# Reordering the GpSimd start-up: constant masks interleaved with the first low-half weight splits

A Trainium2 kernel in raw Bass, reviewed for correctness before it was run.

## The reference

~~~python
import jax, jax.numpy as jnp
from jax import lax
import numpy as np
D_MODEL = 1024
BATCH = 1
SEQ = 1024
DEPTH = 1
HEAD_DIM = 64
N_ATTN_HEADS = 8
N_KV_HEADS = 2
GQA_GROUP = N_ATTN_HEADS // N_KV_HEADS
ATTN_WIDTH = N_ATTN_HEADS * HEAD_DIM
KV_WIDTH = N_KV_HEADS * HEAD_DIM
N_RWKV_HEADS = 8
RWKV_WIDTH = N_RWKV_HEADS * HEAD_DIM
MIX_WIDTH = ATTN_WIDTH + RWKV_WIDTH
WINDOW = 128
BLOCK = 128
DECAY_LORA = 64
ICLR_LORA = 64
GATE_LORA = 128
RWKV_SHIFT_WIDTH = 3 * RWKV_WIDTH + DECAY_LORA + ICLR_LORA + GATE_LORA
IN_WIDTH = ATTN_WIDTH + 2 * KV_WIDTH + RWKV_SHIFT_WIDTH
D_FF = 4 * D_MODEL
RMS_EPS = 1e-6
GN_EPS = 64e-5
L2_EPS = 1e-12
NEG_INF = -1e30
kernel_name = 'hybrid_swa_sink_alibi_rwkv7_block'
def rms_norm(x, g):
    xf = x.astype(jnp.float32)
    y = xf * lax.rsqrt(jnp.mean(xf * xf, axis=-1, keepdims=True) + RMS_EPS)
    return (y * g.astype(jnp.float32)).astype(x.dtype)
def alibi_slopes():
    h = jnp.arange(1, N_ATTN_HEADS + 1, dtype=jnp.float32)
    return jnp.exp2(-8.0 * h / N_ATTN_HEADS)
def sliding_window_attention(q, k, v, sinks):
    B, T = q.shape[0], q.shape[1]
    nb = T // BLOCK
    qb = q.reshape(B, nb, BLOCK, N_KV_HEADS, GQA_GROUP, HEAD_DIM)
    def band(t):
        tp = jnp.pad(t, ((0, 0), (BLOCK, 0), (0, 0), (0, 0)))
        tp = tp.reshape(B, nb + 1, BLOCK, N_KV_HEADS, HEAD_DIM)
        return jnp.concatenate([tp[:, :-1], tp[:, 1:]], axis=2)
    kb, vb = band(k), band(v)
    s = jnp.einsum('bnqkgd,bnskd->bnkgqs', qb, kb).astype(jnp.float32) * (HEAD_DIM ** -0.5)
    qi = jnp.arange(BLOCK)[:, None]
    kj = jnp.arange(2 * BLOCK)[None, :]
    dist = qi - kj + BLOCK
    bias = -alibi_slopes().reshape(N_KV_HEADS, GQA_GROUP, 1, 1) * dist.astype(jnp.float32)
    key_pos = jnp.arange(nb)[:, None] * BLOCK + jnp.arange(2 * BLOCK)[None, :] - BLOCK
    valid = ((dist >= 0) & (dist < WINDOW))[None] & (key_pos >= 0)[:, None, :]
    s = jnp.where(valid[None, :, None, None], s + bias, NEG_INF)
    sink = sinks.astype(jnp.float32).reshape(1, 1, N_KV_HEADS, GQA_GROUP, 1, 1)
    m = jnp.maximum(jnp.max(s, axis=-1, keepdims=True), sink)
    e = jnp.exp(s - m)
    p = e / (jnp.sum(e, axis=-1, keepdims=True) + jnp.exp(sink - m))
    o = jnp.einsum('bnkgqs,bnskd->bnqkgd', p.astype(vb.dtype), vb)
    return o.reshape(B, T, ATTN_WIDTH)
def rwkv7_recurrence(r, w, k, v, a, b):
    B, _, H, N = r.shape
    def step(S, inp):
        rt, wt, kt, vt, at, bt = inp
        sa = jnp.einsum('bhij,bhj->bhi', S, at)
        S = S * wt[:, :, None, :] + sa[..., None] * bt[:, :, None, :] + vt[..., None] * kt[:, :, None, :]
        return S, jnp.einsum('bhij,bhj->bhi', S, rt)
    xs = tuple(jnp.moveaxis(t, 1, 0) for t in (r, w, k, v, a, b))
    S0 = jnp.zeros((B, H, N, N), jnp.float32)
    _, y = lax.scan(step, S0, xs)
    return jnp.moveaxis(y, 0, 1)
def rwkv7_time_mix(xr, xk, xv, xw, xa, xg, w0, w2, a0, a2, g2, k_k, k_a, r_k, ln_w, ln_b):
    out_dtype = xr.dtype
    f = lambda t: t.astype(jnp.float32)
    xr, xk, xv, xw, xa, xg = f(xr), f(xk), f(xv), f(xw), f(xa), f(xg)
    B, T, _ = xr.shape
    heads = lambda t: t.reshape(B, T, N_RWKV_HEADS, HEAD_DIM)
    w_log = -jax.nn.softplus(-(f(w0) + jnp.tanh(xw) @ f(w2))) - 0.5
    decay = jnp.exp(-jnp.exp(w_log))
    a = jax.nn.sigmoid(f(a0) + xa @ f(a2))
    g = jax.nn.sigmoid(xg) @ f(g2)
    kk = heads(xk * f(k_k))
    kk = kk / jnp.maximum(jnp.sqrt(jnp.sum(kk * kk, axis=-1, keepdims=True)), L2_EPS)
    k = xk * (1.0 + (a - 1.0) * f(k_a))
    r_h, k_h, v_h, a_h = heads(xr), heads(k), heads(xv), heads(a)
    y = rwkv7_recurrence(r_h, heads(decay), k_h, v_h, -kk, kk * a_h)
    mu = jnp.mean(y, axis=-1, keepdims=True)
    var = jnp.mean(jnp.square(y - mu), axis=-1, keepdims=True)
    y = ((y - mu) * lax.rsqrt(var + GN_EPS)).reshape(B, T, RWKV_WIDTH) * f(ln_w) + f(ln_b)
    bonus = jnp.sum(r_h * k_h * f(r_k).reshape(N_RWKV_HEADS, HEAD_DIM), axis=-1, keepdims=True) * v_h
    y = (y + bonus.reshape(B, T, RWKV_WIDTH)) * g
    return y.astype(out_dtype)
def setup_inputs(seed: int = 0) -> dict:
    key = jax.random.key(seed)
    ks = jax.random.split(key, 20)
    f32 = jnp.float32
    L = DEPTH
    def nrm(k, shape, scale):
        return jax.random.normal(k, shape, f32) * scale
    return {
        'x': nrm(ks[0], (BATCH, SEQ, D_MODEL), 1.0),
        'attn_norm_g': 1.0 + nrm(ks[1], (L, D_MODEL), 0.02),
        'w_in': nrm(ks[2], (L, D_MODEL, IN_WIDTH), D_MODEL ** -0.5),
        'attn_sinks': nrm(ks[3], (L, N_ATTN_HEADS), 1.0),
        'rwkv_mu': jax.random.uniform(ks[4], (L, RWKV_SHIFT_WIDTH), f32),
        'w0': jax.random.uniform(ks[5], (L, RWKV_WIDTH), f32, -4.0, 0.0),
        'w2': nrm(ks[6], (L, DECAY_LORA, RWKV_WIDTH), 0.5 * DECAY_LORA ** -0.5),
        'a0': nrm(ks[7], (L, RWKV_WIDTH), 0.1),
        'a2': nrm(ks[8], (L, ICLR_LORA, RWKV_WIDTH), ICLR_LORA ** -0.5),
        'g2': nrm(ks[9], (L, GATE_LORA, RWKV_WIDTH), GATE_LORA ** -0.5),
        'k_k': 0.85 + nrm(ks[10], (L, RWKV_WIDTH), 0.02),
        'k_a': 1.0 + nrm(ks[11], (L, RWKV_WIDTH), 0.02),
        'r_k': nrm(ks[12], (L, RWKV_WIDTH), 0.1),
        'ln_x_w': 1.0 + nrm(ks[13], (L, RWKV_WIDTH), 0.02),
        'ln_x_b': nrm(ks[14], (L, RWKV_WIDTH), 0.02),
        'w_out': nrm(ks[15], (L, MIX_WIDTH, D_MODEL), MIX_WIDTH ** -0.5),
        'mlp_norm_g': 1.0 + nrm(ks[16], (L, D_MODEL), 0.02),
        'w_up': nrm(ks[17], (L, D_MODEL, D_FF), D_MODEL ** -0.5),
        'w_down': nrm(ks[18], (L, D_FF, D_MODEL), D_FF ** -0.5),
        'final_norm_g': 1.0 + nrm(ks[19], (D_MODEL,), 0.02),
    }
def reference(x, attn_norm_g, w_in, attn_sinks, rwkv_mu, w0, w2, a0, a2, g2, k_k, k_a, r_k,
              ln_x_w, ln_x_b, w_out, mlp_norm_g, w_up, w_down, final_norm_g):
    B, T, _ = x.shape
    c1 = ATTN_WIDTH
    c2 = c1 + KV_WIDTH
    c3 = c2 + KV_WIDTH
    r1 = RWKV_WIDTH
    r2 = 2 * RWKV_WIDTH
    r3 = 3 * RWKV_WIDTH
    r4 = r3 + DECAY_LORA
    r5 = r4 + ICLR_LORA
    for l in range(DEPTH):
        h = rms_norm(x, attn_norm_g[l])
        z = h @ w_in[l]
        q = z[..., :c1].reshape(B, T, N_ATTN_HEADS, HEAD_DIM)
        ka = z[..., c1:c2].reshape(B, T, N_KV_HEADS, HEAD_DIM)
        va = z[..., c2:c3].reshape(B, T, N_KV_HEADS, HEAD_DIM)
        attn_out = sliding_window_attention(q, ka, va, attn_sinks[l])
        zr = z[..., c3:]
        zr_prev = jnp.pad(zr, ((0, 0), (1, 0), (0, 0)))[:, :-1]
        zs = zr + (zr_prev - zr) * rwkv_mu[l]
        rwkv_out = rwkv7_time_mix(zs[..., :r1], zs[..., r1:r2], zs[..., r2:r3],
                                  zs[..., r3:r4], zs[..., r4:r5], zs[..., r5:],
                                  w0[l], w2[l], a0[l], a2[l], g2[l], k_k[l], k_a[l], r_k[l],
                                  ln_x_w[l], ln_x_b[l])
        x = x + jnp.concatenate([attn_out, rwkv_out], axis=-1) @ w_out[l]
        h = rms_norm(x, mlp_norm_g[l])
        x = x + jnp.square(jax.nn.relu(h @ w_up[l])) @ w_down[l]
    return rms_norm(x, final_norm_g)
_drawn_inputs = setup_inputs
def setup_inputs(seed=0):
    import zlib
    import numpy as np
    out = dict(_drawn_inputs(seed))
    spreads = {}
    factors = {'attn_norm_g': 3.44,
     'w2': 3.881,
     'a0': 3.799,
     'k_k': 200.0,
     'k_a': 6.749,
     'ln_x_w': 196.383,
     'ln_x_b': 200.0,
     'mlp_norm_g': 15.977,
     'final_norm_g': 23.154,
     'attn_sinks': 64.0}
    for name, (base, spread) in spreads.items():
        noise = np.random.default_rng([zlib.crc32(name.encode()), seed]).standard_normal(out[name].shape)
        drawn = base * np.exp(spread * noise) if base else spread * noise
        out[name] = __import__('jax').numpy.asarray(drawn.astype(out[name].dtype))
    for name, factor in factors.items():
        out[name] = (out[name] * factor).astype(out[name].dtype)
    return out
~~~

## The kernel before

This version passed the check below.

Parts that the change does not touch are left out, as marked.

~~~python
from contextlib import ExitStack
import math
import concourse.bass as bass
from concourse import mybir
F32 = mybir.dt.float32
F32R = mybir.dt.float32r
ALU = mybir.AluOpType
ACT = mybir.ActivationFunctionType
AX = mybir.AxisListType
P = 128
SEQ = 1024
D = 1024
KT = D // P
HEAD = 64
HEADS = 8
KV = 2
PAIRS = HEADS // 2
CHUNK = 64
TILES = SEQ // P
CHUNKS = P // CHUNK
HALF = 512
D_FF = 4 * D
Q0, K0, V0, R0 = 0, 4, 5, 6
RK0, RV0, RWA, RG = 10, 14, 18, 19
N_IN = 20
N_SHIFT = N_IN - R0
N_OUT = 8
GROUPS = 4
UNITS = N_IN + N_OUT + GROUPS * 16
RMS_EPS = 1e-6
GN_EPS = 64e-5
L2_EPS = 1e-12
LOG_DECAY = math.exp(-0.5)
SCALE = HEAD ** -0.5
FAR = 1.0e32
LEVELS = CHUNK.bit_length() - 1
C_MU, C_W0, C_A0, C_KK, C_KA, C_RK = 0, 14, 18, 22, 26, 30
C_G1, C_G2, N_VEC = 34, 42, 50
SCHEDULE = [
# ... lines 40 to 48 left out
AFTER = {"y2": 0, "z2": 1, "y3": 2, "z3": 3, "y4": 4, "z4": 5, "y5": 6, "wg": 7}
ORDER = []
# ... lines 51 to 56 left out
MAKES = {
# ... lines 58 to 73 left out
BANK = {name: b for makes in MAKES.values() for name, b in makes}
BANK_USES = {b: [(name, t) for step, t in ORDER for name, to in MAKES.get(step, ()) if to == b] for b in range(8)}
USE = {use: i for uses in BANK_USES.values() for i, use in enumerate(uses)}
READER = {
# ... lines 78 to 99 left out
def build(nc, x, w_all, vec, sinks, w2a2, g2, ln_w, ln_b, fin_g, out):
    with ExitStack() as ctx:
        def sb(name, shape, dt=F32):
            return ctx.enter_context(nc.sbuf_tensor(name, shape, dt))
# ... lines 104 to 108 left out
        BASE = -(-nc.sbuf_base // 64) * 64
        TOP = nc.sbuf_usable_end // 64 * 64
        KB4 = 4 * SEQ
        class Region:
            def __init__(self, base, end=TOP):
                self.at, self.end = base, end
            def __call__(self, name, shape, dt=F32):
# ... lines 116 to 122 left out
        W_AT = TOP - 4 * KB4
# ... lines 124 to 139 left out
        CONST_END = r.at
# ... lines 141 to 156 left out
        A_LV = r("A_LV", [P, 3, HEADS, HEAD])
# ... lines 158 to 173 left out
        LT = [r(f"LT{i}", block) for i in range(2)]
# ... lines 175 to 177 left out
        X = [r(f"X{i}", block) for i in range(2)]
        XT = [r(f"XT{i}", block) for i in range(2)]
        WG = r("WG", [P, HEADS, 2, HEAD])
        QT = A_LV[:, 2].rearrange("p h d -> p (h d)").rearrange("p (a t) -> p a t", t=P)
# ... lines 182 to 185 left out
        IY = LakT
# ... lines 187 to 220 left out
        ps = [ctx.enter_context(nc.psum_tensor(f"bank{i}", [P, 512], F32)) for i in range(8)]
        def sem(name):
            return ctx.enter_context(nc.semaphore(name))
# ... lines 224 to 236 left out
        NAMES = """tw gs gg xw0 aa0 xw1 aa1 xw2 aa2 cs dm dp dpe pm pe e1 e2 pc kx ksq ssm rn rnT kk t2 k2 at kka bt kt
# ... lines 238 to 251 left out
        MIX_UNITS = N_IN
        U_UP = N_IN + N_OUT
# ... lines 254 to 268 left out
        def slot(g, i):
            return 2 * (2 * (g // 2) + i) + g % 2
        def halves(ap, g):
            return ap[HEAD * g:HEAD * (g + 1)]
        def per_chunk(ap):
            return ap.rearrange("p a (c t) -> p (a c) t", c=CHUNKS)
        def spread(ap, n):
            return ap.unsqueeze(2).to_broadcast([P, ap.shape[1], n])
# ... lines 277 to 280 left out
        def run(steps):
            for step, t in ORDER:
                if step in steps:
                    steps[step](t)
        block_ = ctx.enter_context(nc.Block())
        @block_.sync
        def _(sp):
            sp.dma_start(vecs[:], vec).then_inc(consts_in, 16)
            def load_x(i):
                if i >= 2:
# ... lines 291 to 299 left out
            for dst, src in ((w2a2_s, w2a2), (g2_s, g2), (lnw_s, ln_w.to_broadcast([P, 512])),
                             (lnb_s, ln_b.to_broadcast([P, 512])), (sink_s, sinks.to_broadcast([P, HEADS]))):
                sp.dma_start(dst[:], src).then_inc(consts_in, 16)
            def load_w(i):
                for p in range(2):
                    sp.wait_ge(w_hi_ok, 2 * i + p - 1)
                    sp.wait_ge(w_lo_ok, 2 * i + p - 1)
                    sp.dma_start(w_raw[p][:], w_all[2 * i + p]).then_inc(w_in[p], 16)
            with sp.Fori(1, MIX_UNITS // 2 + 1) as i:
                load_w(i)
            sp.wait_ge(done["V_tok"], TILES)
            sp.wait_ge(done["gs"], TILES)
            for i in range(TILES):
                if i >= 2:
                    wait_full(sp, "res_b", i - 2)
                sp.dma_start(xs3[i % 2][:], xv[:, i, :]).then_inc(x_in[i % 2], 16)
            with sp.Fori(MIX_UNITS // 2 + 1, UNITS // 2) as i:
                load_w(i)
            sp.wait_ge(proj_full, 2 * UNITS)
# ... lines 319 to 324 left out
        def _(act):
            def A(o, i, f=ACT.Copy, **kw):
                return nc.scalar.activation(o, i, f, **kw)
            def need(name, n):
                if n > 0:
                    act.wait_ge(done[name], n)
            def split_w(m, p, first=False):
                n = 2 * m + p
                act.wait_ge(w_in[p], 16 * m + 16)
                if not first:
                    act.wait_ge(proj_full, 2 * n - 2)
                    act.wait_ge(w_lo_ok, n - 1)
# ... lines 337 to 341 left out
            for i in range(TILES):
# ... lines 343 to 346 left out
                if i == 0:
                    split_w(0, 0, first=True)
                    split_w(0, 1, first=True)
                else:
                    h_high(i - 1)
            h_high(TILES - 1)
            with act.Fori(1, N_IN // 2) as i:
                for p in range(2):
                    split_w(i, p)
            act.wait_ge(z_ok, N_SHIFT)
            act.wait_ge(consts_in, 96)
            def tanh(t):
                if t:
# ... lines 360 to 378 left out
            def exps(t):
                b = t % 2
                need("cs", t + 1)
                A(pm[b][:], per_chunk(cs[:])[:, :, CHUNK // 2 - 1], ACT.Exp, scale=-LOG_DECAY).then_inc(done["pm"], 1)
                need("dm", t + 1)
                A(pe_[b][:], per_chunk(dm[:])[:, :, CHUNK - 1], ACT.Exp, scale=-LOG_DECAY).then_inc(done["pe"], 1)
                if t:
                    wait_full(act, "tr_k", t - 1)
# ... lines 387 to 409 left out
            def probs(t):
                lo = P if t == 0 else 0
                need("dsink", t + 1)
                A(es[:], es[:], ACT.Exp).then_inc(done["es"], 1)
# ... lines 414 to 420 left out
            def probs_T(t):
                first, by = (1, 2) if t == 0 else (0, 1)
                for g, name in enumerate(("pt00", "pt10", "pt01", "pt11")):
                    wait_full(act, name, t)
                    A(view(sc[g][:].rearrange("p a b -> p (a b)"), 4)[:, first::by, :],
                      view(bank(name)[:], 4)[:, first::by, :]).then_inc(done["pT"], 1)
            def o_T(t):
                wait_full(act, "oT", t)
# ... lines 429 to 450 left out
            def z(k):
                dst, key = (XT, "XT") if k == LEVELS - 1 else (X, "X")
                def level_z(t):
                    for g in range(2):
# ... lines 455 to 461 left out
            def c_(t):
                need("state", 2 * t)
                for c in range(CHUNKS):
                    wait_full(act, f"c{c}", t)
                    for g in range(2):
                        src = halves(view(bank(f"c{c}")[:], PAIRS), g)[:, :, HEAD:]
                        A(halves(psi[c], g)[:, :, HEAD * g:HEAD * (g + 1)], src).then_inc(done["psi"], 1)
            def bv_(t):
                need("yc", t + 1)
# ... lines 471 to 475 left out
            run({"tanh": tanh, "lora": lora, "gs": gs_, "sig": sig, "rnT": norm_T, "exps": exps, "dpe": dpe,
                 "tr_ab": tr_ab, "tr_kv": tr_kv, "p": probs, "pt": probs_T, "oT": o_T, "mrk": mrk, "xt": xt,
                 "lv": lv, "wg": wg, "c": c_, "bv": bv_, "outT": out_T}
                | {f"z{k}": z(k) for k in range(1, LEVELS)} | {f"tx{k}": tx(k) for k in range(2, LEVELS)})
            need("oT", TILES)
            need("rw", TILES)
            need("state", 2 * TILES)
            split_w(N_IN // 2, 0)
            split_w(N_IN // 2, 1)
            for k in range(KT):
                A(u_hi[:, k, :], zT[:, k if k < PAIRS else R0 + k - PAIRS, :]).then_inc(o_hi_ok, 1)
            for j in range(N_OUT):
                act.wait_ge(dve_read, 2 * (N_IN + j) + 2)
                if j >= 2:
                    act.wait_ge(n_lo_ok, j - 1)
                A(h3[j % 2][:], x2[:, j, :], scale=vecs[:, C_G2 + j:C_G2 + j + 1]).then_inc(h3_raw, 1)
                act.wait_ge(h3_raw, j + 1)
                A(n_hi[:, j, :], h3[j % 2][:]).then_inc(n_hi_ok, 1)
                if j >= 2:
                    act.wait_ge(x2_acc, j - 1)
                A(sq3[j % 2][:], x2[:, j, :], ACT.Square).then_inc(x2_sq, 1)
                n = N_IN + j + 2
                split_w(n // 2, n % 2)
            def inside(g, i, first=False):
                for p in range(2):
                    e = 8 * g + 2 * i + p
                    if first and p == 0:
                        act.wait_ge(x2_acc, N_OUT)
                    elif first:
                        act.wait_ge(rs_full, 4)
                    for h in range(2):
                        act.wait_ge(proj_full, 2 * (U_UP + 16 * g + 2 * i + p) + h + 1)
                        A(u_r[p][:, h * HALF:(h + 1) * HALF], ps[2 * p + h][:], ACT.Relu).then_inc(act_read, 1)
                    split_w(U_UP // 2 + 8 * g + i + 1, p)
                    act.wait_ge(u_scaled, e + 1)
                    if first:
                        act.wait_ge(n_lo_ok, KT)
                    else:
                        act.wait_ge(u_lo_ok, e - 1)
                    A(u_f[p][:], u_r[p][:], ACT.Square).then_inc(u_sq, 1)
                    act.wait_ge(u_sq, e + 1)
                    A(u_hi[:, bass.ds(2 * i + p, 1), :], u_f[p][:]).then_inc(u_hi_ok, 1)
            def group(g, first=False, last=False):
                if first:
                    inside(0, 0, first=True)
                with act.Fori(1 if first else 0, 4) as i:
                    inside(g, i)
                m = U_UP // 2 + 8 * g + 4
                with act.Fori(0, 3 if last else 4) as i:
                    for p in range(2):
                        split_w(m + i + 1, p)
            group(0, first=True)
            with act.Fori(1, GROUPS - 1) as g:
                group(g)
            group(GROUPS - 1, last=True)
            for i in range(TILES):
                for j in range(2):
                    f = 2 * TILES + 2 * i + j
                    act.wait_ge(tr_full, f + 1)
                    if f > 2 * TILES:
                        act.wait_ge(fin_sq, f - 2 * TILES)
                    A(sq5[:, 0:HALF], ps[4 + f % 4][:], ACT.Square, accum_out=ss5[:, 2 * i + j:2 * i + j + 1])\
                        .then_inc(fin_sq, 1)
        @block_.gpsimd
        def _(pool):
            G = nc.gpsimd
            steps = [0]
            def step(ins):
                steps[0] += 1
                ins.then_inc(mask_step, 1)
                pool.wait_ge(mask_step, steps[0])
            def select(ap, pattern, base, mult, fill, op=ALU.is_ge):
                step(G.affine_select(out=ap, in_=ap, compare_op=op, fill=fill, base=base, pattern=pattern,
                                     channel_multiplier=mult))
            step(G.memset(ident[:], 0.0))
            select(ident[:], [[-1, P]], 0, 1, 1.0, ALU.not_equal)
            step(G.memset(ones[:], 1.0))
            step(G.memset(neg_half[:], -0.5))
            for p in range(2):
                G.memset(z_tmp[p][:, 0:1], 0.0).then_inc(z_zero, 1)
            def high_h(i):
                for j in range(2):
                    n = 2 * i + j
                    pool.wait_ge(h_hi_ok, n + 1)
                    o = h_hi[:, 4 * j:4 * j + 4, tile(i)]
                    G.tensor_tensor(h_lo[:, 4 * j:4 * j + 4, tile(i)], h_raw[j][:], o.bitcast(F32), ALU.subtract)\
                        .then_inc(h_lo_ok, 1)
            def split_w(m, p):
                pool.wait_ge(w_hi_ok, 2 * m + p + 1)
                G.tensor_tensor(w_lo[p][:], w_raw[p][:], w_hi[p][:].bitcast(F32), ALU.subtract).then_inc(w_lo_ok, 1)
            split_w(0, 0)
            split_w(0, 1)
            def root(ap, ready, n, out_sem):
                pool.wait_ge(ready, n)
                G.tensor_tensor(ap, ap, neg_half[:, 0:ap.shape[1]], ALU.pow).then_inc(out_sem, 1)
            for i in range(TILES):
                high_h(i)
            root(ss1[:], rs_mean, 1, rs_root)
            for mask, first in ((strict, -1), (incl, 0)):
                step(G.memset(mask[:], 1.0))
                select(view(mask[:], CHUNKS), [[CHUNK, CHUNKS], [1, CHUNK]], first, -1, 0.0)
                select(view(mask[:], CHUNKS), [[-CHUNK, CHUNKS], [0, CHUNK]], 0, 1, 0.0)
            for k in range(LEVELS):
                w = 1 << k
                mk = view(level[k][:], P // (2 * w))
                rows, cols = (0, w) if k == 0 else (w, 0)
                step(G.memset(level[k][:], 0.0))
                step(G.memset(mk[:, :, cols:cols + w], 1.0))
                select(mk, [[-2 * w, P // (2 * w)], [0, 2 * w]], -rows, 1, 0.0)
                select(mk, [[2 * w, P // (2 * w)], [0, 2 * w]], rows + w - 1, -1, 0.0)
                step(G.tensor_tensor(level[k][:], level[k][:], ident[:], ALU.add))
            step(G.iota(dist[:], pattern=[[-1, 2 * P]], base=P, channel_multiplier=1,
                        allow_small_or_imprecise_dtypes=True))
            select(dist[:], [[-1, 2 * P]], P, 1, FAR)
            select(dist[:], [[1, 2 * P]], -1, -1, FAR)
            step(G.memset(pair_sel[:], 0.0))
            for g in range(2):
                step(G.memset(halves(pair_sel, g)[:, g:g + 1], 1.0))
            step(G.memset(head_up[:], 1.0))
            select(view(head_up[:], HEADS), [[-1, HEADS], [0, HEAD]], 0, 1, 0.0, ALU.is_equal)
            step(G.tensor_tensor(ident64[:], ident[:, 0:HEAD], ident[:, HEAD:P], ALU.add))
            step(G.memset(keep[:], 1.0))
            step(G.memset(view(keep[:], 2 * PAIRS)[:, :, 0:1], 0.0))
            step(G.memset(rk_w[:], 0.0))
            pool.wait_ge(consts_in, 96)
            for g in range(2):
                step(G.tensor_copy(halves(rk_w, g)[:, :, g], halves(vecs, g)[:, C_RK:C_RK + PAIRS]))
            with pool.Fori(1, N_IN // 2) as i:
                for p in range(2):
                    split_w(i, p)
            def need(name, n):
                if n > 0:
                    pool.wait_ge(done[name], n)
            def TT(o, a, b, op=ALU.mult):
                return G.tensor_tensor(o, a, b, op)
            def channels(c):
                return spread(vecs[:, c:c + PAIRS], P)
            pool.wait_ge(z_ok, N_SHIFT)
            for i in range(2):
                for tns in (phi[i], psi[i], state[i]):
                    o = G.memset(tns[:], 0.0)
            o.then_inc(done["zero"], 1)
            def tanh(t):
                need("at", t)
                TT(kk[:], zT[:, RK0:RK0 + PAIRS, tile(t)], channels(C_KK)).then_inc(done["kx"], 1)
            def li(t):
                need("LT", 2 * t + 2)
                TT(LT[1][:], LT[1][:], across(ident[:], PAIRS), ALU.add).then_inc(done["LI1"], 1)
                need("LI1", t + 1)
                TT(XT[1][:], LT[1][:], across(level[0][:], PAIRS)).then_inc(done["XT1_1"], 1)
                need("QT", t)
                TT(per_chunk(rq[:]), per_chunk(rt[:]), spread(pm[t % 2][:], CHUNK)).then_inc(done["rq"], 1)
            def cum(t):
                need("ssm", t + 1)
                TT(rn8[:], rn8[:], neg_half[:], ALU.pow).then_inc(done["rn"], 1)
                need("aa1", t + 1)
                G.tensor_scalar(aa[:], aa[:], 0.5, 0.5, ALU.mult, ALU.add).then_inc(done["aa2"], 1)
            def gs_(t):
                need("gs", t + 1)
                G.tensor_scalar(gs[t % 2][:], gs[t % 2][:], 0.5, 0.5, ALU.mult, ALU.add).then_inc(done["gg"], 1)
            def exps(t):
                need("dm", t + 1)
                need("cs", t + 1)
                TT(xw[:], dm[:], xw[:], ALU.subtract).then_inc(done["dp"], 1)
                need("pm", t + 1)
                need("pe", t + 1)
                TT(pc[t % 2][:], pm[t % 2][:], pe_[t % 2][:]).then_inc(done["pc"], 1)
            def dpe(t):
                need("kk", t + 1)
                need("t2", t + 1)
                TT(aa[:], aa[:], kk[:]).then_inc(done["kka"], 1)
            def abk(t):
                need("kka", t + 1)
                need("e2", t + 1)
                if t:
                    wait_full(pool, "mrk1", t - 1)
                TT(bt[:], aa[:], e2[:]).then_inc(done["bt"], 1)
                need("e1", t + 1)
                TT(rt[:], zT[:, R0:R0 + PAIRS, tile(t)], e1[:]).then_inc(done["rt"], 1)
            def hats(t):
                need("bt", t + 1)
                need("pe", t + 1)
                TT(per_chunk(dm[:]), per_chunk(bt[:]), spread(pe_[t % 2][:], CHUNK)).then_inc(done["bh"], 1)
                need("rt", t + 1)
                need("k2", t + 1)
                TT(e1[:], zT[:, R0:R0 + PAIRS, tile(t)], k2[:]).then_inc(done["rk"], 1)
            def mrk_m(t):
                for g in range(2):
                    need("MrkR", 2 * t + g + 1)
                    TT(MrkT[g][:], MrkT[g][:], across(incl[:], PAIRS)).then_inc(done["MrkT"], 1)
            def z5(t):
                wait_full(pool, f"tx0_{LEVELS - 1}", t)
                need("pc", t + 1)
                TT(diag, across(ident64[:], 2 * PAIRS), spread(pc[t % 2][:], HEAD)).then_inc(done["diag"], 1)
            def bv_(t):
                need("V_tok", t + 1)
                need("bonus", t + 1)
                need("yn3", t)
                TT(bv[:], V_tok[t % 2][:], spread(bonus[t % 2][:], HEAD)).then_inc(done["bv"], 1)
                need("bv", t + 1)
                TT(bv[:], bv[:], view(lnb_s[:], HEADS), ALU.add).then_inc(done["bvb"], 1)
            def var(t):
                need("rs", t + 1)
                TT(rstd8[:], var8[:], neg_half[:], ALU.pow).then_inc(done["rstd"], 1)
            run({"tanh": tanh, "li": li, "cum": cum, "gs": gs_, "exps": exps, "dpe": dpe, "abk": abk, "hats": hats,
                 "mrk_m": mrk_m, f"z{LEVELS - 1}": z5, "bv": bv_, "var": var})
            split_w(N_IN // 2, 0)
            split_w(N_IN // 2, 1)
            for k in range(0, KT, 2):
                pool.wait_ge(o_hi_ok, k + 1)
                TT(u_lo[:, k, :], zT[:, k if k < PAIRS else R0 + k - PAIRS, :], u_hi[:, k, :].bitcast(F32), ALU.subtract)\
                    .then_inc(o_lo_ok, 1)
            for j in range(N_OUT):
                pool.wait_ge(n_hi_ok, j + 1)
                TT(n_lo[:, j, :], h3[j % 2][:], n_hi[:, j, :].bitcast(F32), ALU.subtract).then_inc(n_lo_ok, 1)
                n = N_IN + j + 2
                split_w(n // 2, n % 2)
            root(rs8[:], rs_mean, 2, rs_root)
            def group(g, last=False):
                with pool.Fori(0, 4) as i:
                    for p in range(2):
                        split_w(U_UP // 2 + 8 * g + i + 1, p)
                        pool.wait_ge(u_hi_ok, 8 * g + 2 * i + p + 1)
                        c = bass.ds(2 * i + p, 1)
                        TT(u_lo[:, c, :], u_f[p][:].unsqueeze(1), u_hi[:, c, :].bitcast(F32), ALU.subtract)\
                            .then_inc(u_lo_ok, 1)
                with pool.Fori(0, 3 if last else 4) as i:
                    for p in range(2):
                        split_w(U_UP // 2 + 8 * g + 4 + i + 1, p)
            with pool.Fori(0, GROUPS - 1) as g:
                group(g)
            group(GROUPS - 1, last=True)
            for i in range(TILES):
                root(rs5[:, i:i + 1], fin_rs, 2 * i + 2, fin_root)
        @block_.vector
        def _(dve):
            V = nc.vector
            def need(name, n):
                if n > 0:
                    dve.wait_ge(done[name], n)
            dve.wait_ge(consts_in, 16)
            for i in range(TILES):
                for j in range(2):
# ... lines 719 to 722 left out
                    V.tensor_tensor(h_raw[j][:], view(ps[4 + n % 4][:], 4),
                                    spread(vecs[:, C_G1 + 4 * j:C_G1 + 4 * j + 4], P), ALU.mult)\
                        .then_inc(h_raw_ok, 1)
            def factors(n, sums, diagonal):
                V.tensor_scalar(sums[:], sums[:], 1.0 / D, RMS_EPS, ALU.mult, ALU.add).then_inc(rs_mean, 1)
                dve.wait_ge(rs_root, n)
                V.tensor_tensor(diagonal, across(ident[:], TILES), spread(sums[:], P), ALU.mult).then_inc(rs_diag, 1)
            def copy_factors(n, dst):
                for h in range(2):
# ... lines 732 to 749 left out
            def shift(m):
                for p in range(2):
# ... lines 752 to 761 left out
                    dve.wait_ge(z_diff, n - R0 + 1)
                    V.scalar_tensor_tensor(out=zn, in0=zn, scalar=vecs[:, bass.ds(n - R0 + C_MU, 1)], in1=now,
                                           op0=ALU.mult, op1=ALU.add).then_inc(z_ok, 1)
            with dve.Fori(0, R0 // 2) as i:
                plain(i)
            dve.wait_ge(z_zero, 2)
            with dve.Fori(R0 // 2, N_IN // 2) as i:
                shift(i)
            def TT(o, a, b, op=ALU.mult):
                return V.tensor_tensor(o, a, b, op)
            def channels(c):
                return spread(vecs[:, c:c + PAIRS], P)
            dve.wait_ge(z_ok, N_SHIFT)
            dve.wait_ge(consts_in, 96)
            dve.wait_ge(done["zero"], 1)
            def lora(t):
                wait_full(dve, "lora_w", t)
                TT(xw[:], view(bank("lora_w")[:], PAIRS), channels(C_W0), ALU.add).then_inc(done["xw0"], 1)
                wait_full(dve, "lora_a", t)
                need("bt", t)
                TT(aa[:], view(bank("lora_a")[:], PAIRS), channels(C_A0), ALU.add).then_inc(done["aa0"], 1)
            def ssq(t):
                wait_full(dve, "ss", t)
# ... lines 785 to 787 left out
            def cum(t):
                need("xw1", t + 1)
                V.tensor_scalar(xw[:], xw[:], 0.5, 0.5, ALU.mult, ALU.add).then_inc(done["xw2"], 1)
                need("xw2", t + 1)
                if t:
                    wait_full(dve, "tr_a", t - 1)
                V.tensor_tensor_scan(cs[:].rearrange("p a b -> p (a b)"), keep[:], xw[:].rearrange("p a b -> p (a b)"),
                                     0.0, ALU.mult, ALU.add).then_inc(done["cs"], 1)
            def mid(t):
                need("cs", t + 1)
                if t:
                    wait_full(dve, "tr_b", t - 1)
                TT(per_chunk(dm[:]), per_chunk(cs[:]),
                   per_chunk(cs[:])[:, :, CHUNK // 2 - 1:CHUNK // 2].to_broadcast([P, 2 * PAIRS, CHUNK]), ALU.subtract)\
                    .then_inc(done["dm"], 1)
            def rx(t):
# ... lines 804 to 807 left out
                V.scalar_tensor_tensor(out=k2[:], in0=aa[:], scalar=-1.0, in1=channels(C_KA),
                                       op0=ALU.add, op1=ALU.mult).then_inc(done["t2"], 1)
                need("t2", t + 1)
                V.scalar_tensor_tensor(out=k2[:], in0=k2[:], scalar=1.0, in1=zT[:, RK0:RK0 + PAIRS, tile(t)],
                                       op0=ALU.add, op1=ALU.mult).then_inc(done["k2"], 1)
            def abk(t):
                need("k2", t + 1)
# ... lines 815 to 822 left out
            def hats(t):
                b = t % 2
                need("at", t + 1)
                need("pm", t + 1)
                TT(per_chunk(cs[:]), per_chunk(at[:]), spread(pm[b][:], CHUNK)).then_inc(done["ah"], 1)
                need("kt", t + 1)
                need("pe", t + 1)
                need("bt", t + 1)
                TT(per_chunk(e2[:]), per_chunk(kt[:]), spread(pe_[b][:], CHUNK)).then_inc(done["kh"], 1)
            def scores(groups):
                def biased(t):
                    lo = P if t == 0 else 0
                    if t:
                        wait_full(dve, "oT", t - 1)
                    need("rden", t)
                    for g, name in groups:
                        wait_full(dve, name, t)
                        for i in range(2):
                            head = 2 * (g // 2) + i + PAIRS * (g % 2)
                            slope = 2.0 ** -(head + 1)
                            V.scalar_tensor_tensor(out=sc[g][:, i, lo:], in0=dist[:, lo:], scalar=-slope / SCALE,
                                                   in1=bank(name)[:, 2 * P * i + lo:2 * P * (i + 1)],
                                                   op0=ALU.mult, op1=ALU.add).then_inc(done["sc"], 1)
                        need("sc", 8 * t + 2 * g + 2)
                        V.tensor_reduce(mx[:, slot(g, 0):slot(g, 1) + 1:2], sc[g][:, :, lo:], AX.X, ALU.max)\
# ... lines 848 to 859 left out
            def den_(t):
                need("es", t + 1)
                need("p", 8 * t + 8)
                TT(den[:], es[:], sums[:], ALU.add).then_inc(done["den"], 1)
                need("den", t + 1)
                V.reciprocal(den[:], den[:]).then_inc(done["rden"], 1)
            def o_(t):
                wait_full(dve, "o", t)
                need("rden", t + 1)
                TT(view(sc[0][:].rearrange("p a b -> p (a b)"), HEADS), view(bank("o")[:], HEADS), spread(den[:], HEAD))\
                    .then_inc(done["o"], 1)
            def masked(name, dst, mask, key):
                def evacuate(t):
                    if t and name == "mrb":
                        wait_full(dve, "yy", t - 1)
                    for g in range(2):
                        n = f"{name}{g}"
                        wait_full(dve, n, t)
                        TT(dst[g][:], view(bank(n)[:], PAIRS), across(mask[:], PAIRS)).then_inc(done[key], 1)
                return evacuate
            def li(t):
                need("LT", 2 * t + 1)
                TT(LT[0][:], LT[0][:], across(ident[:], PAIRS), ALU.add).then_inc(done["LI0"], 1)
                need("LI0", t + 1)
                TT(XT[0][:], LT[0][:], across(level[0][:], PAIRS)).then_inc(done["XT1_0"], 1)
            def y(k):
                def level_y(t):
                    for g in range(2):
                        n = f"y{g}_{k}"
                        wait_full(dve, n, t)
                        TT(IY[g][:], view(bank(n)[:], PAIRS), across(level[k][:], PAIRS)).then_inc(done["IY"], 1)
                return level_y
            def wg(t):
# ... lines 893 to 895 left out
            def rq_(t):
                wait_full(dve, "rq", t)
                need("rq", t + 1)
                TT(QT[:], view(bank("rq")[:], PAIRS), rq[:], ALU.add).then_inc(done["QT"], 1)
            def c_(t):
                need("diag", t + 1)
                dg = diag.rearrange("p (a c) d -> p a c d", c=CHUNKS)
                for c in range(CHUNKS):
                    need("psi", 4 * t + 2 * c + 2)
                    for g in range(2):
                        TT(halves(phi[c], g)[:, :, HEAD * g:HEAD * (g + 1)],
                           halves(view(bank(f"c{c}")[:], PAIRS), g)[:, :, 0:HEAD], halves(dg, g)[:, :, c, :],
                           ALU.add).then_inc(done["phi"], 1)
            def advance(c):
                def new_state(t):
# ... lines 911 to 914 left out
                    elif t:
                        wait_full(dve, "st1", t - 1)
                    TT(state[1 - c][:], view(bank(f"st{c}")[:], PAIRS), psi[c][:], ALU.add).then_inc(done["state"], 1)
                return new_state
            yh = view(yc[:].rearrange("p a b -> p (a b)"), HEADS)
            def mu_(t):
                wait_full(dve, "yy", t)
                V.tensor_reduce(mu8[:], view(bank("yy")[:], HEADS), AX.X, ALU.add).then_inc(done["mu"], 1)
                need("mu", t + 1)
                if t:
                    wait_full(dve, "outT", t - 1)
                V.scalar_tensor_tensor(out=yh, in0=spread(mu8[:], HEAD), scalar=-1.0 / HEAD,
                                       in1=view(bank("yy")[:], HEADS), op0=ALU.mult, op1=ALU.add).then_inc(done["yc"], 1)
            def var_(t):
                need("ysq", t + 1)
                V.tensor_reduce(var8[:], view(y_sq[:].rearrange("p a b -> p (a b)"), HEADS), AX.X, ALU.add)\
                    .then_inc(done["var"], 1)
                need("var", t + 1)
                V.tensor_scalar(var8[:], var8[:], 1.0 / HEAD, GN_EPS, ALU.mult, ALU.add).then_inc(done["rs"], 1)
            def yn(t):
                need("rstd", t + 1)
                TT(yh, yh, spread(rstd8[:], HEAD)).then_inc(done["yn1"], 1)
                need("yn1", t + 1)
                TT(yc[:], yc[:], view(lnw_s[:], PAIRS)).then_inc(done["yn2"], 1)
            def gate_(t):
                need("yn2", t + 1)
                need("bvb", t + 1)
                TT(yh, yh, bv[:], ALU.add).then_inc(done["yn3"], 1)
                need("yn3", t + 1)
                wait_full(dve, "gate", t)
# ... lines 945 to 962 left out
            for j in range(N_OUT):
                for h in range(2):
                    n = N_IN + j
                    dve.wait_ge(proj_full, 2 * n + h + 1)
                    o = x2[:, j, h * HALF:(h + 1) * HALF]
                    V.tensor_tensor(o, o, ps[2 * (n % 2) + h][:], ALU.add).then_inc(dve_read, 1)
                dve.wait_ge(x2_sq, j + 1)
                if j:
                    dve.wait_ge(x2_acc, j)
                    V.tensor_tensor(acc3[:], acc3[:], sq3[j % 2][:], ALU.add).then_inc(x2_acc, 1)
                else:
                    V.tensor_copy(acc3[:], sq3[0][:]).then_inc(x2_acc, 1)
# ... lines 975 to 995 left out
            for i in range(TILES):
                c = slice(i, i + 1)
                dve.wait_ge(fin_sq, 2 * i + 2)
                V.tensor_tensor(rs5[:, c], ss5[:, 2 * i:2 * i + 1], ss5[:, 2 * i + 1:2 * i + 2], ALU.add).then_inc(fin_rs, 1)
                dve.wait_ge(fin_rs, 2 * i + 1)
                V.tensor_scalar(rs5[:, c], rs5[:, c], 1.0 / D, RMS_EPS, ALU.mult, ALU.add).then_inc(fin_rs, 1)
                dve.wait_ge(fin_root, i + 1)
                for j in range(2):
# ... lines 1004 to 1008 left out
        def _(pe):
            M = nc.tensor.matmul
# ... lines 1011 to 1013 left out
            def turn(read, source, i):
                for j in range(2):
# ... lines 1016 to 1020 left out
                    o.then_inc(tr_full, 1)
            def unit(m, p, hi, lo, ready=lambda k: None, halves=((0, 1),)):
                n = 2 * m + p
                pe.wait_ge(w_hi_ok, n + 1)
# ... lines 1025 to 1056 left out
            pe.wait_ge(rs_ok, 2)
            pe.wait_ge(dve_read, 2 * N_IN)
            pe.wait_ge(z_ok, N_SHIFT)
            pe.wait_ge(consts_in, 96)
            pe.wait_ge(done["zero"], 1)
            def four(name, t, f):
# ... lines 1063 to 1269 left out
            def mixed_ready(k):
                pe.wait_ge(o_lo_v if k % 2 else o_lo_ok, k // 2 + 1)
            unit(N_IN // 2, 0, u_hi, u_lo, mixed_ready)
            unit(N_IN // 2, 1, u_hi, u_lo)
            with pe.Fori(1, N_OUT // 2) as i:
                for p in range(2):
                    pe.wait_ge(dve_read, 2 * N_IN + 4 * i + 2 * p - 2)
                    unit(N_IN // 2 + i, p, u_hi, u_lo)
            def block_ready(k):
                pe.wait_ge(n_lo_ok, k + 1)
            def up(g, first=False):
                for p in range(2):
                    pe.wait_ge(dve_read, 2 * (N_IN + N_OUT + 8 * g) - 2 * (1 - p))
                    if first:
                        unit(U_UP // 2, p, n_hi, n_lo, block_ready)
# ... lines 1285 to 1297 left out
            def down(g):
                def inside_ready(k):
                    if k == 0 or k == KT - 1:
                        pe.wait_ge(u_lo_ok, 8 * g + (KT if k else KT - 1))
                with pe.Fori(0, 4) as i:
                    for p in range(2):
                        pe.wait_ge(act_read, 2 * (8 * g + 8) - 2 * (1 - p))
                        pe.wait_ge(dve_read, 2 * (N_IN + N_OUT + 8 * g + 2 * i + p - 1))
                        unit(U_UP // 2 + 8 * g + 4 + i, p, u_hi, u_lo, inside_ready)
            up(0, first=True)
            down(0)
            with pe.Fori(1, GROUPS) as g:
                up(g)
                down(g)
            pe.wait_ge(dve_read, 2 * (N_IN + N_OUT + 8 * GROUPS))
            for i in range(TILES):
                turn(fin_y, lambda k: x2[:, k, tile(i)], i)
def kernel(x, attn_norm_g, w_in, attn_sinks, rwkv_mu, w0, w2, a0, a2, g2, k_k, k_a, r_k,
# ... lines 1316 to 1346 left out
    aps = [nc.dram_tensor(f"in_{n}", a.shape, F32, kind="ExternalInput").ap() for n, a in ins.items()]
    out = nc.dram_tensor("out_0", x.shape, F32, kind="ExternalOutput").ap()
# ... lines 1349 to 1352 left out
~~~

## The change

GpSimd used to build the chunk masks, the level masks and the other constants in one long run between the norm root and the second weight pair, so the tensor engine waited for the low half of unit 2's weights. The change groups the constants into three functions. It builds the chunk masks first, while GpSimd would otherwise wait for data, and places the level masks and remaining constants around the splits of weight pair 1. The projection loop on GpSimd then starts at pair 2.

~~~diff
--- before.py
+++ after.py
@@ -562,46 +562,54 @@
                         .then_inc(h_lo_ok, 1)
             def split_w(m, p):
                 pool.wait_ge(w_hi_ok, 2 * m + p + 1)
                 G.tensor_tensor(w_lo[p][:], w_raw[p][:], w_hi[p][:].bitcast(F32), ALU.subtract).then_inc(w_lo_ok, 1)
+            def chunk_masks():
+                for mask, first in ((strict, -1), (incl, 0)):
+                    step(G.memset(mask[:], 1.0))
+                    select(view(mask[:], CHUNKS), [[CHUNK, CHUNKS], [1, CHUNK]], first, -1, 0.0)
+                    select(view(mask[:], CHUNKS), [[-CHUNK, CHUNKS], [0, CHUNK]], 0, 1, 0.0)
+            def level_masks():
+                for k in range(LEVELS):
+                    w = 1 << k
+                    mk = view(level[k][:], P // (2 * w))
+                    rows, cols = (0, w) if k == 0 else (w, 0)
+                    step(G.memset(level[k][:], 0.0))
+                    step(G.memset(mk[:, :, cols:cols + w], 1.0))
+                    select(mk, [[-2 * w, P // (2 * w)], [0, 2 * w]], -rows, 1, 0.0)
+                    select(mk, [[2 * w, P // (2 * w)], [0, 2 * w]], rows + w - 1, -1, 0.0)
+                    step(G.tensor_tensor(level[k][:], level[k][:], ident[:], ALU.add))
+            def other_constants():
+                step(G.iota(dist[:], pattern=[[-1, 2 * P]], base=P, channel_multiplier=1,
+                            allow_small_or_imprecise_dtypes=True))
+                select(dist[:], [[-1, 2 * P]], P, 1, FAR)
+                select(dist[:], [[1, 2 * P]], -1, -1, FAR)
+                step(G.memset(pair_sel[:], 0.0))
+                for g in range(2):
+                    step(G.memset(halves(pair_sel, g)[:, g:g + 1], 1.0))
+                step(G.memset(head_up[:], 1.0))
+                select(view(head_up[:], HEADS), [[-1, HEADS], [0, HEAD]], 0, 1, 0.0, ALU.is_equal)
+                step(G.tensor_tensor(ident64[:], ident[:, 0:HEAD], ident[:, HEAD:P], ALU.add))
+                step(G.memset(keep[:], 1.0))
+                step(G.memset(view(keep[:], 2 * PAIRS)[:, :, 0:1], 0.0))
+                step(G.memset(rk_w[:], 0.0))
+                pool.wait_ge(consts_in, 96)
+                for g in range(2):
+                    step(G.tensor_copy(halves(rk_w, g)[:, :, g], halves(vecs, g)[:, C_RK:C_RK + PAIRS]))
+            chunk_masks()
             split_w(0, 0)
             split_w(0, 1)
             def root(ap, ready, n, out_sem):
                 pool.wait_ge(ready, n)
                 G.tensor_tensor(ap, ap, neg_half[:, 0:ap.shape[1]], ALU.pow).then_inc(out_sem, 1)
             for i in range(TILES):
                 high_h(i)
             root(ss1[:], rs_mean, 1, rs_root)
-            for mask, first in ((strict, -1), (incl, 0)):
-                step(G.memset(mask[:], 1.0))
-                select(view(mask[:], CHUNKS), [[CHUNK, CHUNKS], [1, CHUNK]], first, -1, 0.0)
-                select(view(mask[:], CHUNKS), [[-CHUNK, CHUNKS], [0, CHUNK]], 0, 1, 0.0)
-            for k in range(LEVELS):
-                w = 1 << k
-                mk = view(level[k][:], P // (2 * w))
-                rows, cols = (0, w) if k == 0 else (w, 0)
-                step(G.memset(level[k][:], 0.0))
-                step(G.memset(mk[:, :, cols:cols + w], 1.0))
-                select(mk, [[-2 * w, P // (2 * w)], [0, 2 * w]], -rows, 1, 0.0)
-                select(mk, [[2 * w, P // (2 * w)], [0, 2 * w]], rows + w - 1, -1, 0.0)
-                step(G.tensor_tensor(level[k][:], level[k][:], ident[:], ALU.add))
-            step(G.iota(dist[:], pattern=[[-1, 2 * P]], base=P, channel_multiplier=1,
-                        allow_small_or_imprecise_dtypes=True))
-            select(dist[:], [[-1, 2 * P]], P, 1, FAR)
-            select(dist[:], [[1, 2 * P]], -1, -1, FAR)
-            step(G.memset(pair_sel[:], 0.0))
-            for g in range(2):
-                step(G.memset(halves(pair_sel, g)[:, g:g + 1], 1.0))
-            step(G.memset(head_up[:], 1.0))
-            select(view(head_up[:], HEADS), [[-1, HEADS], [0, HEAD]], 0, 1, 0.0, ALU.is_equal)
-            step(G.tensor_tensor(ident64[:], ident[:, 0:HEAD], ident[:, HEAD:P], ALU.add))
-            step(G.memset(keep[:], 1.0))
-            step(G.memset(view(keep[:], 2 * PAIRS)[:, :, 0:1], 0.0))
-            step(G.memset(rk_w[:], 0.0))
-            pool.wait_ge(consts_in, 96)
-            for g in range(2):
-                step(G.tensor_copy(halves(rk_w, g)[:, :, g], halves(vecs, g)[:, C_RK:C_RK + PAIRS]))
-            with pool.Fori(1, N_IN // 2) as i:
+            split_w(1, 0)
+            level_masks()
+            split_w(1, 1)
+            other_constants()
+            with pool.Fori(2, N_IN // 2) as i:
                 for p in range(2):
                     split_w(i, p)
             def need(name, n):
                 if n > 0:
~~~

## The check

The check is the build for the chip, then a run in the instruction-level simulator with its race detector on. The run must end, and the outputs must be finite and agree with the reference within bounds. The ways it can end:

A. it passes
B. a data race: two accesses to the same memory (SBUF, PSUM or DRAM) that nothing orders, a PSUM bank conflict among them
C. a semaphore race: a wait that different increments can meet, or an increment or clear that is not ordered with a wait and can change what the wait sees
D. deadlock or hang: instructions wait on each other for ever, whether the build finds the cycle, the simulator stops, or the run times out
E. NaN or inf turns up in an output or on the way
F. wrong values: finite, but they differ from the reference by more than the check allows
G. a read of memory that was never written or still holds another tile's data, or an access out of bounds
H. the build refuses the kernel: no space, an operand or instruction that the hardware rules do not allow, or a check of the builder such as low-precision accumulation
I. the chip stops the program with an error

## The review, before the run

The same instructions run before and after; only their order on the GpSimd queue differs. The risks are counts tied to position, a new cycle of waits, and memory written earlier than before.

**`mask_step` counts.** `step` numbers instructions with a Python counter. The first four steps (ident memset, ident select, ones, neg_half) stay first. After them the order is still chunk masks, level masks, other constants. Every constant keeps its old step number, so any wait on `mask_step` in the omitted code keeps its meaning. `split_w`, `high_h` and `root` do not touch this semaphore.

**Trips of `split_w`.** The old order was pair 0, then `Fori(1, 10)`. The new one is pair 0, (1,0), (1,1), then `Fori(2, 10)`. Units 0 to 19 each appear once and in order, so `w_lo_ok` still reaches 20 before the mixing stage. The waits are `w_hi_ok >= 3` and `>= 4` for the peeled pair, then 5 onward.

**WAR on `w_lo`.** Split (1,0) overwrites `w_lo[0]`, which PE reads in unit 0. It waits for `w_hi_ok >= 3`. ACT's split with n=2 runs only after `act.wait_ge(proj_full, 2 * n - 2)`, so `proj_full >= 2` and both halves of unit 0 are finished. For (1,1), n=3 gives `proj_full >= 4`, so unit 1 is finished. The ordering is the same as before.

**`w_raw` reload.** SP waits for `w_hi_ok` and `w_lo_ok >= 2i+p-1`. For i=1 these are 1 and 2, met by pair 0; for i=2 they are 3 and 4, met by the peeled pair.

**Deadlock.** Chunk masks wait only on their own steps. Split (1,0) needs ACT's n=2 split, which needs unit 0 complete and `w_lo_ok >= 1`. Unit 0 needs `h_hi`, `h_lo` and weight pair 0. GpSimd has issued all its share by then, including `root(ss1[:], rs_mean, 1, rs_root)`, so a DVE wait on `rs_root` cannot close a cycle. Split (1,1) needs unit 1 and `w_lo_ok >= 2`, also independent of the later masks. `pool.wait_ge(consts_in, 96)` now follows pair 1. SP issues those DMAs ahead of its weight loop, so they do not depend on GpSimd reaching pair 2. Six DMAs of 16 give 96.

**Consumers of the masks.** PE and DVE wait for `done["zero"]`, incremented after all the constants on the same queue. Each constant step is itself waited on. `rk_w` still copies from `vecs` after 96. `ident64` and the level additions read `ident`, finished at step 2. The slice of `neg_half` used by the roots is untouched.

**GpSimd to GpSimd.** Every select that rereads its own mask is separated from the previous write by the `mask_step` wait. No split reads a mask.

**Least trusted place: early writes to `strict` and `incl`.** They are now written before `high_h`, when the x staging and `h_raw` are live. The allocation lines are not shown, and this kernel overlays buffers. If either mask shared bytes with a buffer that dies before the norm root, the move would be a race. The old code already wrote them while PE read `h_hi` and `h_lo` and the weights were moving, without a wait on PE, so they cannot share with those. Each is only 512 bytes per partition, and a constants area closed by `CONST_END = r.at` suggests their own space. Level masks and other constants remain after the root, so they gain no overlap with norm buffers.

**Build and numerics.** The helpers use names already defined (`view`, `halves`, `select`, `level`). Shapes, dtypes, operands and arithmetic are unchanged, and no value is computed in a different order.

Chances: A 90%, B 4%, C 1%, D 2%, E 0.5%, F 1%, G 0.5%, H 0.5%, I 0.5%.

Forecast: A

## The result

The version passed the check.

## Which parts matter

Each of these was run through the same check:

- the change without its part at lines 574 to 603 (from `for mask, first in ((strict, -1), (incl, 0)):`) of the kernel before: passed the check

## Why

The change reorders one engine's queue. Every instruction it moves still appears once, so the questions are position-dependent counts, reuse of `w_lo` and `w_raw`, new cycles of waits, and earlier writes.

**Counts.** `split_w` ran for pair 0 and then `Fori(1, N_IN // 2)`. It now runs for pair 0, then `split_w(1, 0)`, `split_w(1, 1)`, then `with pool.Fori(2, N_IN // 2) as i:`. Units 0 to 19 each occur once, in order. A loop still starting at 1 would split pair 1 twice: `w_lo_ok` would run two ahead, and its repeated `w_hi_ok` waits of 3 and 4 would already be met, so `w_lo` could be rewritten under a reader (not run).

**Reuse of `w_lo`.** The third split overwrites `w_lo[0]`, which unit 0 uses. It waits for `pool.wait_ge(w_hi_ok, 2 * m + p + 1)`, here 3. ACT gives that third increment only after `act.wait_ge(proj_full, 2 * n - 2)` with n = 2, that is after both halves of unit 0. For the fourth split the wait is 4, behind `proj_full >= 4`. The mask work placed between these splits supplies no part of this order.

**Reuse of `w_raw`.** SP waits for both `w_hi_ok` and `w_lo_ok` at `2 * i + p - 1`. The trip i = 2 needs 3 and 4. The peeled splits supply them on `w_lo_ok`, and ACT's splits of the same pair supply them on `w_hi_ok`.

**No cycle.** In GpSimd order, the wait for `w_hi_ok >= 3` stands after `high_h` for all tiles and after `root(ss1[:], rs_mean, 1, rs_root)`. ACT's n = 2 split needs its weight load, unit 0 and `w_lo_ok >= 1`, and GpSimd's share of these was issued earlier. `pool.wait_ge(consts_in, 96)` now follows pair 1. Its six DMAs stand before SP's `load_w` loop, so they do not wait on a later split. Moving `other_constants()` ahead of `high_h` would put that wait before work that SP's `load_x` may depend on. Whether that would hang turns on lines left out (not run).

**Constants and their readers.** PE and DVE wait for `done["zero"]`, which the same GpSimd queue increments after all the constants. Each constant is itself waited on inside `step`. The builds keep their relative order, so their `mask_step` numbers stay the same: chunk masks take steps 5 to 10 in both versions.

**Early writes to `strict` and `incl`.** These are the only constants that move ahead of the splits of pair 0, `high_h` and the root. The writes of pair 1 to `w_lo` also come earlier, but the waits above order them. The allocations are left out. Two runs decide it as far as the simulator sees. The full change passed. The run without the part at lines 574 to 603 also passed; there `chunk_masks()` ran early and the old inline block built both masks again after the root. Neither run showed the early writes meeting a live buffer.

In that second run the repeated masks take six more steps, so every later constant's number rises by six. It still passed, so no wait elsewhere that the shift may have met early changed the result. It also kept `Fori(1, ...)`, so the early masks do not depend on the peeled pair.

**Not settled.** No faulty variant was run, so the slips above are read from the code. No run isolates the peeled pair with the masks left in place. No timing is shown, so nothing says whether the reordering saves time.

## On a chip

The pass leaves open whether the reordering saves time on a chip. The Trainium skill's page "SBUF — State Buffer" describes an exclusive port pair shared by VectorE and GpSimd, so masks built beside other VectorE work may block or be blocked; nothing shown measures this kernel on a chip.

## The review in hindsight

The forecast was right. The deciding step was the WAR check on `w_lo`: it carried the wait `w_hi_ok >= 3` back through ACT's `act.wait_ge(proj_full, 2 * n - 2)` with n = 2 to the end of unit 0. That showed the order comes from the waits and not from the masks that used to stand between the splits. Counting units 0 to 19 once each closed the other main risk.

The place it trusted least, the early writes to `strict` and `incl`, was well chosen, because no wait shown orders these early writes against an earlier user of the same bytes. It argued safety partly from the name `CONST_END`, which suggests separate space without proving it, and it kept 4% for B. Both runs with early chunk masks passed.

It relied on the step numbers staying equal. That is true of this version, but the run with the masks built twice shows that the result survives a shift of six in the later numbers.

## What to carry to other kernels

When work is reordered on one engine's queue, count each peeled and looped trip so that every unit occurs once, and trace each buffer's reuse through the semaphores to see that the order never came from the moved work. Then list which writes now happen earlier, and check what else may live in those bytes at that time. Place each moved wait after everything that its signaller needs from the same queue.
